# Attention value stage overlapped with transposes, AdaLN weight loads split into their own strands, and a retuned set of scheduler constants

A Trainium2 kernel in Tile, reviewed for correctness before it was run.

## The reference

~~~python
import math
import jax, jax.numpy as jnp
from jax import lax
import numpy as np
D_MODEL = 1024
BATCH = 1
SEQ = 512
DEPTH = 2
GRID_W = 64
CTX_LEN = 256
N_GROUPS = 4
GROUP_W = D_MODEL // N_GROUPS
HEADS = 4
HEAD_DIM = GROUP_W // HEADS
CHUNK = 128
DIFF_QK = HEAD_DIM // 2
ROT_HALF = DIFF_QK // 2
ROPE_THETA = 10000.0
Q_BLOCK = 128
D_FF = 2816
EPS = 1e-6
G_AU, G_AV, G_BX, G_BB, G_BC, G_CF, G_DQ, G_DK, G_DV = range(9)
IN_COLS = 9 * GROUP_W
KV_COL0 = G_DK * GROUP_W
kernel_name = 'hybrid_parallel_head_dit_block'
def rmsnorm(x, g=None):
    xf = x.astype(jnp.float32)
    y = xf * lax.rsqrt(jnp.mean(xf * xf, axis=-1, keepdims=True) + EPS)
    if g is not None:
        y = y * g.astype(jnp.float32)
    return y.astype(x.dtype)
def adaln_params(cvec, w_ada, b_ada):
    m = jax.nn.silu(cvec) @ w_ada + b_ada
    return jnp.split(m, 6, axis=-1)
def modulate(h, shift, scale):
    return h * (1 + scale) + shift
def group(z, i):
    return z[..., i * GROUP_W:(i + 1) * GROUP_W]
def dwconv3(x, w):
    xp = jnp.pad(x, ((0, 0), (1, 1), (0, 0)))
    return xp[:, :-2] * w[0] + xp[:, 1:-1] * w[1] + xp[:, 2:] * w[2]
def mixer_a(z, ws, bs):
    B, N, _ = z.shape
    u = jax.nn.gelu(group(z, G_AU))
    v = rmsnorm(jax.nn.gelu(group(z, G_AV)).reshape(B, N, HEADS, HEAD_DIM))
    v = v.reshape(B, N // CHUNK, CHUNK, HEADS, HEAD_DIM)
    mixed = jnp.einsum('hpq,bcqhd->bcphd', ws, v) + bs.T[:, :, None]
    return u * mixed.reshape(B, N, GROUP_W)
def mixer_b(z, w):
    return group(z, G_BB) * dwconv3(group(z, G_BC) * group(z, G_BX), w)
def mixer_c(z):
    B, N, _ = z.shape
    f = group(z, G_CF).reshape(B, N, HEADS, HEAD_DIM).astype(jnp.float32)
    F = jnp.fft.fft2(f, axes=(1, 3), norm='ortho').real
    return F.astype(z.dtype).reshape(B, N, GROUP_W)
def apply_rope_2d(t, ang_r, ang_c):
    def rot(u, ang):
        cos = jnp.cos(ang)[None, :, None, None, :].astype(u.dtype)
        sin = jnp.sin(ang)[None, :, None, None, :].astype(u.dtype)
        u1, u2 = u[..., :ROT_HALF // 2], u[..., ROT_HALF // 2:]
        return jnp.concatenate([u1 * cos - u2 * sin, u2 * cos + u1 * sin], axis=-1)
    return jnp.concatenate([rot(t[..., :ROT_HALF], ang_r), rot(t[..., ROT_HALF:], ang_c)], axis=-1)
def diff_attend(q, k, v, lam):
    s = jnp.einsum('bqhmd,bkhmd->bhmqk', q, k).astype(jnp.float32) * (DIFF_QK ** -0.5)
    p = jax.nn.softmax(s, axis=-1)
    a = p[:, :, 0] - lam * p[:, :, 1]
    return jnp.einsum('bhqk,bkhd->bqhd', a.astype(v.dtype), v)
def diff_out(o, g, lam_init):
    B, N = o.shape[0], o.shape[1]
    return (rmsnorm(o, g) * (1 - lam_init)).reshape(B, N, GROUP_W)
def conv_ffn(h, w_up, conv_w, w_down):
    up = h @ w_up
    a, b = up[..., :D_FF], up[..., D_FF:]
    return (jax.nn.silu(dwconv3(a, conv_w)) * b) @ w_down
def trunk_layer(x, xc, c, c_ctx, ang_r, ang_c, layer_idx, ctx_out,
                w_ada, b_ada, g1, g2, w_in, gm_ws, gm_bs, sc_w,
                lq1, lk1, lq2, lk2, subln_g, w_out, w_up, ffn_conv, w_down):
    B, N, _ = x.shape
    L = xc.shape[1]
    sh1, sc1, gt1, sh2, sc2, gt2 = [m[:, None, :] for m in adaln_params(c, w_ada, b_ada)]
    shc1, scc1, gtc1, shc2, scc2, gtc2 = adaln_params(c_ctx, w_ada, b_ada)
    lam_init = 0.8 - 0.6 * math.exp(-0.3 * layer_idx)
    f32 = jnp.float32
    lam = (jnp.exp(jnp.sum(lq1.astype(f32) * lk1.astype(f32)))
           - jnp.exp(jnp.sum(lq2.astype(f32) * lk2.astype(f32))) + lam_init)
    h = modulate(rmsnorm(x, g1), sh1, sc1)
    hc = modulate(rmsnorm(xc, g1), shc1, scc1)
    z = h @ w_in
    zc_kv = hc @ w_in[:, KV_COL0:]
    kc = zc_kv[..., :GROUP_W].reshape(B, L, HEADS, 2, DIFF_QK)
    vc = zc_kv[..., GROUP_W:].reshape(B, L, HEADS, HEAD_DIM)
    q = apply_rope_2d(group(z, G_DQ).reshape(B, N, HEADS, 2, DIFF_QK), ang_r, ang_c)
    k = apply_rope_2d(group(z, G_DK).reshape(B, N, HEADS, 2, DIFF_QK), ang_r, ang_c)
    v = group(z, G_DV).reshape(B, N, HEADS, HEAD_DIM)
    k_all = jnp.concatenate([kc, k], axis=1)
    v_all = jnp.concatenate([vc, v], axis=1)
    qb = q.reshape(B, N // Q_BLOCK, Q_BLOCK, HEADS, 2, DIFF_QK).swapaxes(0, 1)
    o = lax.map(lambda qi: diff_attend(qi, k_all, v_all, lam), qb)
    o = o.swapaxes(0, 1).reshape(B, N, HEADS, HEAD_DIM)
    mix = jnp.concatenate([mixer_a(z, gm_ws, gm_bs), mixer_b(z, sc_w), mixer_c(z),
                           diff_out(o, subln_g, lam_init)], axis=-1)
    x = x + gt1 * (mix @ w_out)
    x = x + gt2 * conv_ffn(modulate(rmsnorm(x, g2), sh2, sc2), w_up, ffn_conv, w_down)
    if not ctx_out:
        return x, None
    zc = hc @ w_in[:, :KV_COL0]
    qc = group(zc, G_DQ).reshape(B, L, HEADS, 2, DIFF_QK)
    oc = diff_attend(qc, kc, vc, lam)
    mixc = jnp.concatenate([mixer_a(zc, gm_ws, gm_bs), mixer_b(zc, sc_w), mixer_c(zc),
                            diff_out(oc, subln_g, lam_init)], axis=-1)
    xc = xc + gtc1 * (mixc @ w_out)
    xc = xc + gtc2 * conv_ffn(modulate(rmsnorm(xc, g2), shc2, scc2), w_up, ffn_conv, w_down)
    return x, xc
def setup_inputs(seed: int = 0) -> dict:
    key = jax.random.key(seed)
    ks = jax.random.split(key, 24)
    D = D_MODEL
    def nrm(k, shape, scale):
        return jax.random.normal(k, shape, jnp.float32) * scale
    return {
        'x': nrm(ks[0], (BATCH, SEQ, D), 1.0),
        'c': nrm(ks[1], (BATCH, D), 1.0),
        'ctx': nrm(ks[2], (BATCH, CTX_LEN, D), 1.0),
        'c_ctx': nrm(ks[3], (D,), 1.0),
        'w_ada': nrm(ks[4], (DEPTH, D, 6 * D), 0.5 * D ** -0.5),
        'b_ada': nrm(ks[5], (DEPTH, 6 * D), 0.02),
        'norm1_g': 1.0 + nrm(ks[6], (DEPTH, D), 0.02),
        'norm2_g': 1.0 + nrm(ks[7], (DEPTH, D), 0.02),
        'w_in': nrm(ks[8], (DEPTH, D, IN_COLS), D ** -0.5),
        'gmlp_ws': nrm(ks[9], (DEPTH, HEADS, CHUNK, CHUNK), CHUNK ** -0.5),
        'gmlp_bs': 1.0 + nrm(ks[10], (DEPTH, HEADS, CHUNK), 0.02),
        'sconv_w': nrm(ks[11], (DEPTH, 3, GROUP_W), 3 ** -0.5),
        'lambda_q1': nrm(ks[12], (DEPTH, DIFF_QK), 0.1),
        'lambda_k1': nrm(ks[13], (DEPTH, DIFF_QK), 0.1),
        'lambda_q2': nrm(ks[14], (DEPTH, DIFF_QK), 0.1),
        'lambda_k2': nrm(ks[15], (DEPTH, DIFF_QK), 0.1),
        'subln_g': 1.0 + nrm(ks[16], (DEPTH, HEAD_DIM), 0.02),
        'w_out': nrm(ks[17], (DEPTH, D, D), D ** -0.5),
        'ffn_w_up': nrm(ks[18], (DEPTH, D, 2 * D_FF), D ** -0.5),
        'ffn_conv_w': nrm(ks[19], (DEPTH, 3, D_FF), 3 ** -0.5),
        'ffn_w_down': nrm(ks[20], (DEPTH, D_FF, D), D_FF ** -0.5),
        'final_g': 1.0 + nrm(ks[21], (D,), 0.02),
    }
def reference(x, c, ctx, c_ctx, w_ada, b_ada, norm1_g, norm2_g, w_in, gmlp_ws, gmlp_bs,
              sconv_w, lambda_q1, lambda_k1, lambda_q2, lambda_k2, subln_g, w_out,
              ffn_w_up, ffn_conv_w, ffn_w_down, final_g):
    N = x.shape[1]
    ROWS = N // GRID_W
    row = jnp.broadcast_to(jnp.arange(ROWS, dtype=jnp.float32)[:, None], (ROWS, GRID_W)).reshape(-1)
    col = jnp.broadcast_to(jnp.arange(GRID_W, dtype=jnp.float32)[None, :], (ROWS, GRID_W)).reshape(-1)
    inv_freq = ROPE_THETA ** (-jnp.arange(0, ROT_HALF, 2, dtype=jnp.float32) / ROT_HALF)
    ang_r = row[:, None] * inv_freq
    ang_c = col[:, None] * inv_freq
    xc = ctx
    for l in range(DEPTH):
        x, xc = trunk_layer(
            x, xc, c, c_ctx, ang_r, ang_c, l, l < DEPTH - 1,
            w_ada[l], b_ada[l], norm1_g[l], norm2_g[l], w_in[l], gmlp_ws[l], gmlp_bs[l],
            sconv_w[l], lambda_q1[l], lambda_k1[l], lambda_q2[l], lambda_k2[l], subln_g[l],
            w_out[l], ffn_w_up[l], ffn_conv_w[l], ffn_w_down[l])
    return rmsnorm(x, final_g)
_drawn_inputs = setup_inputs
def setup_inputs(seed=0):
    import zlib
    import numpy as np
    out = dict(_drawn_inputs(seed))
    spreads = {}
    factors = {'norm1_g': 5.099,
     'norm2_g': 19.57,
     'gmlp_bs': 64.0,
     'lambda_q1': 8.0,
     'lambda_k1': 6.384,
     'lambda_q2': 8.0,
     'lambda_k2': 8.0,
     'subln_g': 200.0,
     'final_g': 20.601}
    for name, (base, spread) in spreads.items():
        noise = np.random.default_rng([zlib.crc32(name.encode()), seed]).standard_normal(out[name].shape)
        drawn = base * np.exp(spread * noise) if base else spread * noise
        out[name] = __import__('jax').numpy.asarray(drawn.astype(out[name].dtype))
    for name, factor in factors.items():
        out[name] = (out[name] * factor).astype(out[name].dtype)
    return out
~~~

## The kernel before

This version passed the check below.

Parts that the change does not touch are left out, as marked.

~~~python
import math
from contextlib import ExitStack
import numpy as np
import concourse.bass as bass
import concourse.tile as tile
from concourse import mybir
F32 = mybir.dt.float32
F32R = mybir.dt.float32r
AF = mybir.ActivationFunctionType
ALU = mybir.AluOpType
AX = mybir.AxisListType
PSUM = bass.MemoryType.PSUM
D = 1024
SEQ = 512
CTX = 256
TOK = SEQ + CTX
DEPTH = 2
HEADS = 4
HD = 64
DFF = 2816
NFF = DFF // 128
EPS = 1e-6
G_AU, G_AV, G_BX, G_BB, G_BC, G_CF, G_DQ, G_DK, G_DV = range(9)
LAT = (0, SEQ, 0)
CTXG = (SEQ, CTX, 1)
FFN_CHUNKS = [4] + [2] * 7 + [4]
SCALE = (HD // 2) ** -0.5
NDFT = 260
V_BADA = 0
V_G1 = 48
V_G2 = 56
V_SC = 64
V_FC = 70
V_BS = 136
V_SG = 140
V_LAM = 141
V_L = 269
V_FG = DEPTH * V_L
V_C = V_FG + 8
V_CC = V_C + 8
V_N = V_CC + 8
NS = 44
INF = float("inf")
SEM = 0.06
PEM = 0.06
def quads(l, f):
    return l in QUADS and f >= PLAIN[l]
def lam_init(l):
    return 0.8 - 0.6 * math.exp(-0.3 * l)
def span(ap):
    dims = ap.ap
    p0, lo = divmod(ap.offset, dims[0][0])
# ... lines 53 to 59 left out
TABLES = (AF.Exp, AF.Sqrt, AF.Silu, AF.Gelu_apprx_tanh)
TAB = 1.3
class Sched:
    BW = 390
    LAT = dict(sp=2.0, act=2.0, pool=3.0)
    def __init__(self, nc):
        self.nc = nc
        self.T = dict(pe=0.0, act=0.0, dve=0.0, pool=0.0, sp=0.0)
        self.dclk = 0.0
        self.port = 0.0
        self.now = 0.0
        self.busy = {}
        self.strands = []
        self.W, self.R = {}, {}
        self.table = None
        self.full = False
        self.count = 0
    def spawn(self, gen, prio):
        st = [prio, self.count, gen, None]
        self.count += 1
        self.strands.append(st)
        self.strands.sort(key=lambda s: s[:2])
        self._advance(st)
    def _advance(self, st):
        try:
            st[3] = next(st[2])
        except StopIteration:
            self.strands.remove(st)
    def _after(self, table, ap, e):
        name, lo, hi, p, q = span(ap)
        return max((r[4] + (SEM if r[5] != e else 0.0) for r in table.get(name, ())
                    if r[0] < hi and r[1] > lo and r[2] < q and r[3] > p), default=0.0)
    def _note(self, table, ap, t, e):
        name, lo, hi, p, q = span(ap)
        old = [r for r in table.get(name, ()) if not (lo <= r[0] and r[1] <= hi and p <= r[2] and r[3] <= q)]
        old.append((lo, hi, p, q, t, e))
        table[name] = old
    def _ready(self, req):
        if callable(req):
            return req()
        opts, outs, ins, lock = req
        t = [(max(self._deps(o[0], outs, ins) + (PEM if o[0] == "pe" else 0.0), self.T[o[0]],
                  self.port if o[0] in lock else 0.0), o[1]) for o in opts]
        return min(t, key=lambda v: v[0] + v[1])[0] if RDY else min(t)[0]
    def _deps(self, e, outs, ins):
        t = 0.0
        for i in ins:
            t = max(t, self._after(self.W, i, e))
        for o in outs:
            t = max(t, self._after(self.W, o, e), self._after(self.R, o, e))
        return t
    def run(self, until):
        while not until():
            best = None
            for st in self.strands:
                t = self._ready(st[3])
                if t <= self.now:
                    best = st
                    break
                if best is None or t < best[4]:
                    best = st[:4] + [t, st]
            if best is None:
# ... lines 122 to 127 left out
            self._advance(best)
    def op(self, opts, outs, ins, lock=()):
        yield opts, outs, ins, lock
        start = {o[0]: max(self.T[o[0]], self._deps(o[0], outs, ins), self.port if o[0] in lock else 0.0) for o in opts}
        e, cost, emit = min(opts, key=lambda o: start[o[0]] + o[1])[:3]
        for func in [o[3] for o in opts if o[0] == e and len(o) > 3 and o[3] in TABLES]:
            if func != self.table:
                self.table = func
                cost += TAB
        for full in [o[4] for o in opts if len(o) > 4]:
            if full != self.full:
                self.full = full
                cost += SWC
        end = start[e] + cost
        self.T[e] = end
        if e in lock:
            self.port = end
        self.busy[e] = self.busy.get(e, 0) + cost
        emit()
        for i in ins:
            name, *box = span(i)
            self.R.setdefault(name, []).append((*box, end, e))
        for o in outs:
            self._note(self.W, o, end, e)
    def dma(self, out, in_, queues=("sp",), as_=None):
        nc = self.nc
        eng = dict(sp=nc.sync, act=nc.scalar, pool=nc.gpsimd)
        cost = dict(sp=SPC, act=0.41, pool=0.55)
        sb = [ap for ap in (out, in_) if ap.space != bass.MemoryType.DRAM]
        outs = [out] if out.space != bass.MemoryType.DRAM else []
        ins = [in_] if in_.space != bass.MemoryType.DRAM else []
        n = 1
        for d in sb[0].shape:
            n *= d
        t0 = dict(self.T)
        yield from self.op([(q, cost[q], lambda q=q: eng[q].dma_start(*(as_ or (out, in_)))) for q in queues], outs, ins)
        e = next(q for q in queues if self.T[q] != t0[q])
        self.dclk = max(self.dclk, self.T[e]) + 4 * n / self.BW / 1e3
        t = self.dclk + self.LAT[e]
        for o in outs:
            self._note(self.W, o, t, "dma")
        for i in ins:
            self.R[i.tensor.name].append((*span(i)[1:], t, "dma"))
    def dma_add(self, out, in_):
        yield from self.op([("pool", 0.9, lambda: self.nc.gpsimd.dma_start(out, in_, accum_op=ALU.add))], [], [in_])
        n = 1
        for d in in_.shape:
            n *= d
        self.dclk = max(self.dclk, self.T["pool"]) + 8 * n / self.BW / 1e3
        self.R[in_.tensor.name].append((*span(in_)[1:], self.dclk + 4.0, "dma"))
    @staticmethod
    def n(ap):
        r = 1
        for d in ap.shape[1:]:
            r *= d
        return r
    def mms(self, items, more=False):
        def emit():
            for o, l, r, a, b in items:
                self.nc.tensor.matmul(o, l, r, start=a, stop=b, skip_group_check=more)
        cost = 0.0
        for o, l, r, a, b in items:
            c = max(0.06 if r.dtype == F32 else 0.111, self.n(r) * 0.000449 + 0.004)
            if r.dtype == F32:
                c *= 4 if self.n(l) > 64 else 2.245 if self.n(l) > 32 else 1.05
            cost += c
        yield from self.op([("pe", cost, emit, None, items[0][2].dtype == F32)], [i[0] for i in items[:1] + items[-1:]],
                           [ap for i in items for ap in i[1:3]])
    def trs(self, items, ident):
        def emit():
            for o, i in items:
                self.nc.tensor.transpose(o, i, ident)
        yield from self.op([("pe", 0.096 * len(items), emit, None, True)], [i[0] for i in items], [i[1] for i in items])
    def _act(self, out, in_, func, bias=None, scale=1.0, accum=None):
        k = {}
        ins = [in_]
        cost = 0.2 + self.n(in_) / 1200
        for key, v in (("bias", bias), ("scale", scale)):
            if v is None:
                continue
            k[key] = v
            if not isinstance(v, float):
                ins.append(v)
                cost += 0.05
        outs = [out]
        if accum is not None:
            k["accum_out"] = accum
            outs.append(accum)
            cost += 0.2
        return ("act", cost, lambda: self.nc.scalar.activation(out, in_, func, **k), func), outs, ins
    def act(self, *a, **k):
        o, outs, ins = self._act(*a, **k)
        yield from self.op([o], outs, ins)
    def copy(self, out, in_, eng=("act",)):
        n = self.n(in_)
        opts = []
# ... lines 224 to 228 left out
        yield from self.op(opts, [out], [in_])
    def tt(self, out, a, b, op, eng=("dve",)):
        n = self.n(out)
        opts = []
# ... lines 233 to 249 left out
    def ts(self, out, a, s1, s2, op0, op1=None):
# ... lines 251 to 253 left out
        yield from self.op([("dve", 0.15 + self.n(out) / (1920 if fast else 960),
                             lambda: self.nc.vector.tensor_scalar(out, a, s1, s2, op0=op0, **k))], [out], ins)
    def scale(self, out, a, s, eng):
        n = self.n(out)
        opts = dict(act=0.28 + n / 1200, dve=0.15 + n / (960 if a.space == bass.MemoryType.PSUM else 1920),
# ... lines 259 to 262 left out
        yield from self.op([(e, opts[e], emit[e]) for e in eng], [out], [a, s], ("pool",))
    def vec(self, cost, emit, outs, ins):
        yield from self.op([("dve", cost, emit)], outs, ins)
    def recip(self, out, in_):
        yield from self.vec(0.15 + self.n(in_) * 6.2e-3, lambda: self.nc.vector.reciprocal(out, in_), [out], [in_])
    def reduce(self, out, in_, op):
        yield from self.vec(0.157 + self.n(in_) / 960,
                            lambda: self.nc.vector.tensor_reduce(out, in_, axis=AX.X, op=op), [out], [in_])
    def split(self, hi, lo, src, cp=("act",), sub=None):
        if sub is None:
            sub = ("dve",) if src.space == bass.MemoryType.PSUM else ("dve", "pool")
# ... lines 274 to 281 left out
class Slots:
# ... lines 283 to 297 left out
    def get(self, name, dt=F32, keep=0):
# ... lines 299 to 302 left out
        t = f[2].tile(self.shape, dt, tag=self.tag, name=name, **self.kw)
# ... lines 304 to 357 left out
def build(tc, a, out):
    nc = tc.nc
    es = ExitStack()
    with es:
        const = es.enter_context(tc.tile_pool(name="const", bufs=1))
        WRP = es.enter_context(tc.tile_pool(name="WR", bufs=NWR))
        WHP = es.enter_context(tc.tile_pool(name="WH", bufs=NWH))
        sm = es.enter_context(tc.tile_pool(name="sm", bufs=8))
        SP = es.enter_context(tc.tile_pool(name="S", bufs=NS))
        PP = es.enter_context(tc.tile_pool(name="P", bufs=1, space=PSUM))
        dram = es.enter_context(tc.tile_pool(name="dram", bufs=1, space=bass.MemoryType.DRAM))
        es.enter_context(tc.manual_schedule())
        K = Sched(nc)
        S = Slots(K, SP, [128, TOK], "s", NS)
        P = Banks(K, PP.tile([128, 4096], F32, name="banks"))
        WR = Slots(K, WRP, [128, 4 * NDFT], "wr", NWR)
        WHI = Slots(K, WHP, [128, 4 * NDFT], "wh", NWH)
        WLO = Slots(K, WHP, [128, 4 * NDFT], "wl", NWH)
        extra = []
        def open_extra():
            pool = tc.tile_pool(name="SX", bufs=NX)
# ... lines 379 to 387 left out
        def small(name, n):
            return sm.tile([128, n], F32, tag=f"sm{n}", name=name, bufs=2 if n > 64 else 6)
        xd = dram.tile([8, 128, SEQ], F32, name="xd")
        xacc = [dram.tile([8, 128, TOK], F32, name=f"xacc{l}") for l in range(DEPTH)]
        vec = const.tile([128, V_N], F32, name="vec")
        mats = const.tile([128, 200], F32, name="mats")
        ident, total, total2 = mats[:, 0:128], mats[:, 128:160], mats[:, 160:192]
        row = [mats[:, 192 + q:193 + q] for q in range(8)]
        d64 = (const.tile([128, 256], F32R, name="d64h"), const.tile([128, 256], F32R, name="d64l"))
        mhalf = const.tile([128, 12], F32, name="mhalf")
        nc.vector.memset(mhalf, -0.5)
        eps = const.tile([128, 1], F32, name="eps")
        nc.vector.memset(eps, EPS)
        sl = const.tile([128, 8, 32], F32, name="sl")
        nc.vector.memset(sl, 0.0)
        ada = [const.tile([128, 48, 2], F32, name=f"ada{l}") for l in range(DEPTH)]
        acol = {(l, w): const.tile([128, 8, 2], F32, name=f"acol{l}{w}") for l in range(DEPTH) for w in range(2)}
        neglam = [const.tile([128, 1], F32, name=f"neglam{l}") for l in range(DEPTH)]
        gcol = [const.tile([128, 1], F32, name=f"gcol{l}") for l in range(DEPTH)]
# ... lines 407 to 529 left out
        def unit(key):
            assert order[asked[0]] == key, (order[asked[0]], key)
            asked[0] += 1
            yield from K.when(lambda: key in units)
            return units.pop(key)
        def unit_done(*us):
            for hi, lo in us:
                WHI.put(hi)
                WLO.put(lo)
        def bias(l, j0, n):
            return vec[:, l * V_L + V_BADA + j0:l * V_L + V_BADA + j0 + n].unsqueeze(2).to_broadcast([128, n, 2])
        def ada_blocks(l, js, nv, AR, silu, junk):
            for j in js:
                w = yield from AR.get("adaw")
                yield from K.dma(w, a["w_adaT"][l, j])
                if l and ADAG:
                    yield from K.when(lambda: len(units) >= ADAG and not state.get("norm"))
                for v in range(nv):
                    d = ada[l][:, j, v:v + 1]
                    yield from K.stt(w if v == nv - 1 else junk, w, 1.0, silu[:, v, :], ALU.mult, ALU.mult, accum=d)
                AR.put(w)
                d = ada[l][:, j:j + 1, 0:nv]
                yield from K.tt(d, d, bias(l, j, 1)[:, :, 0:nv], ALU.add)
                done_ada.add((l, j))
        def ada_pair(raw, jj, keep=0):
            p = yield from P.get("adap", 1, keep=KF())
            yield from K.mms([(p[32 * (k % 4):32 * (k % 4) + 32, 0:256], sl[:, k, :],
                               raw[k // 3][:, 256 * (k % 3):256 * (k % 3) + 256], k < 4, k >= 4) for k in range(8)])
            S.put(*raw)
            row = yield from S.get("adarow")
            yield from K.copy(row[:, 0:256], p[:, 0:256], ("act", "dve"))
            yield from K.trs([(p[:, 256 + 128 * i:384 + 128 * i], row[:, 128 * i:128 * i + 128]) for i in range(2)], ident)
            S.put(row)
            js = slice(jj[0], jj[1] + 1, jj[1] - jj[0])
            d = ada[0][:, js, :]
            yield from K.reduce(d, p[:, 256:512].rearrange("p (i r c) -> p i c r", i=2, r=4)[:, :, 0:2, :], ALU.add)
            P.put(p)
            yield from K.tt(d, d, vec[:, V_BADA + js.start:V_BADA + js.stop:js.step].unsqueeze(2).to_broadcast([128, 2, 2]),
                            ALU.add)
            done_ada.update((0, j) for j in jj)
        def load_pair(b, keep=0):
            raw = []
            for i in range(3):
                n = 768 if i < 2 else 512
                w = yield from S.get("adaw", keep=keep)
                yield from K.dma(w[:, 0:n], a["w_ada0"][b, i][:, 0:n])
                raw.append(w)
            return raw
        done_ada = set()
        def gt(l, which, j, v):
            return ada[l][:, 8 * which + j, v:v + 1]
        def make_a(l, which, nv=2):
            g0 = l * V_L + (V_G1 if which == 0 else V_G2)
            s0 = 8 if which == 0 else 32
            yield from K.stt(acol[l, which][:, :, 0:nv], ada[l][:, s0:s0 + 8, 0:nv], 1.0,
                             vec[:, g0:g0 + 8].unsqueeze(2).to_broadcast([128, 8, nv]), ALU.add, ALU.mult)
            done_ada.add((l, "a", which))
        def sumsq(x, ss, j, g, eng=("dve", "pool")):
            c = slice(g[0], g[0] + g[1])
            if j == 0:
                yield from K.act(ss[:, c], x[j][:, c], AF.Square)
            else:
# ... lines 592 to 594 left out
                S.put(sq)
        def rstd_of(r, ss, groups, scale, heads=False):
            tot, parts = (total2, 2) if heads else (total, 1)
            m = 128 // parts
# ... lines 599 to 612 left out
        def make_h(l, which, j, x, r, h, groups, keep=False):
            A = acol[l, which]
# ... lines 615 to 683 left out
        def rope(p, groups, res, key):
            T = TOK if len(groups) == 2 else SEQ
# ... lines 686 to 700 left out
            S.put(y)
            res[key] = (hi, lo, T)
        tabs = {}
        def rope_tables():
            if not tabs:
                tabs["busy"] = True
                yield from K.when(lambda: state.get("pairs") == 8)
                tabs["cos"] = yield from S.get("cos")
                yield from K.dma(tabs["cos"][:, 0:SEQ], a["cos"], ("pool",))
                tabs["sin"] = yield from S.get("sin")
                yield from K.dma(tabs["sin"][:, 0:SEQ], a["sin"], ("pool",))
            yield from K.when(lambda: "sin" in tabs)
            return tabs["cos"], tabs["sin"]
        def stack(hl, order, r):
            st = yield from S.get("stk", F32R, keep=KA)
            w = hl[2]
            if STK2:
                for o in range(2):
                    src = hl[o][32 * r:32 * r + 32, 0:w].bitcast(F32)
                    if order[1]:
                        whole, at = st[:, 0:w], st[:, 0:w].rearrange("(a b p) w -> b p a w", a=2, b=2)[o]
                    else:
                        whole = st[64 * o:64 * o + 64, 0:w]
                        at = whole.rearrange("(a p) w -> p a w", a=2)
                    yield from K.dma(whole.bitcast(F32), src, STKQ, (at.bitcast(F32), src.unsqueeze(1).to_broadcast([32, 2, w])))
                return st
            for i, o in enumerate(order):
                yield from K.dma(st[32 * i:32 * i + 32, 0:w].bitcast(F32), hl[o][32 * r:32 * r + 32, 0:w].bitcast(F32),
                                 STKQ)
            return st
        def make_stacks(res, stk):
            for t in range(2):
                yield from K.when(lambda: (t, "q") in res and (t, "k") in res)
                hq, hk = res[t, "q"], res[t, "k"]
                for hh in range(2):
                    yield from K.when(lambda: len(stk) < 2)
                    got = []
                    for r in (2 * hh, 2 * hh + 1):
# ... lines 739 to 742 left out
                S.put(*hq[:2], *hk[:2])
        def scores(l, h, qt, kts, sk, res):
            full = len(kts) == 6
            mx, nm, s = small("mx", 2), small("nm", 2), small("s", 2)
# ... lines 747 to 771 left out
            K.spawn(combine(l, pm, pc, s, c, res, qt), PCMB[l])
        def combine(l, pm, pc, s, c, res, qt):
            yield from K.recip(s, s)
            yield from K.tt(c, s[:, 1:2], neglam[l], ALU.mult)
            yield from K.scale(pm[0], pm[0], s[:, 0:1], SCQ)
            yield from K.stt(pm[0], pm[1], c, pm[0], ALU.mult, ALU.add)
            if pc is None:
                S.put(pm[1])
            res[qt] = (pm[0], pc if pc is not None else pm[0])
        def attend(l, with_ctx, stk, v2, oTs, aq):
            for h in range(HEADS):
                yield from K.when(lambda: h in stk)
                for qt in range(6 if with_ctx else 4):
                    kts = list(range(6)) if qt < 4 else [4, 5]
                    yield from K.when(lambda: len(aq) < NAQ)
                    res = {}
                    aq.append((h, qt, kts, res))
                    yield from scores(l, h, qt, kts, stk[h], res)
                for q, k in stk.pop(h):
                    S.put(q, k)
        def attend_v(l, with_ctx, v2, oTs, aq, grp, mix):
            for h in range(HEADS):
                if h % 2 == 0:
                    oT = yield from S.get("oT")
                for qp in range(3 if with_ctx else 2):
                    yield from K.when(lambda: len(aq) >= 2 and all(j[3] for j in aq[0:2]))
                    j0, j1 = aq[0], aq[1]
                    kts = j0[2]
                    aa = [j[3][j[1]] for j in (j0, j1)]
                    at = []
                    for g0 in range(0, len(kts), 3):
                        sub = kts[g0:g0 + 3]
                        t = yield from S.get("aT")
                        tp = yield from P.get("T", (len(sub) + 1) // 2, keep=0)
                        yield from K.trs([(tp[:, 256 * i + 128 * q:256 * i + 128 * q + 128],
                                           aa[q][0][:, 128 * (g0 + i):128 * (g0 + i) + 128])
                                          for i in range(len(sub)) for q in range(2)], ident)
                        w = 256 * len(sub)
                        yield from K.copy(t[:, 0:w], tp[:, 0:w], ("act", "dve"))
                        P.put(tp)
                        at += [(kt, t, 256 * i) for i, kt in enumerate(sub)]
                    S.put(aa[0][1], aa[1][1])
                    del aq[0:2]
                    o = yield from P.get("O", 1, keep=0)
                    for part in [at] if AVALL else [at[i:i + 2] for i in range(0, len(at), 2)]:
                        yield from K.mms([(o[64 * (kt % 2):64 * (kt % 2) + 64, 0:256],
                                           v2[h // 2][:, 128 * kt + 64 * (h % 2):128 * kt + 64 * (h % 2) + 64],
                                           t[:, c0:c0 + 256], kt - kts[0] < 2, kt > kts[-1] - 2) for kt, t, c0 in part])
                    own = slice(64 * (h % 2), 64 * (h % 2) + 64)
                    oth = slice(64 - 64 * (h % 2), 128 - 64 * (h % 2))
                    tmp = small("otmp", 256)
                    yield from K.copy(tmp[own], o[own, 0:256], ("act", "dve"))
                    dst = oT[own, 256 * qp:256 * qp + 256]
                    yield from K.tt(dst, o[oth, 0:256], tmp[own], ALU.add)
                    P.put(o)
                    S.put(*{id(x[1]): x[1] for x in at}.values())
                if h % 2:
                    S.put(v2[h // 2])
                    oTs[h // 2] = oT
            state["attention"] = False
            for t in range(2):
                K.spawn(attend_out(l, t, oTs[t], grp, mix), 1)
        def attend_out(l, t, oT, groups, mix):
            w = TOK if len(groups) == 2 else SEQ
            sq = yield from S.get("osq")
            yield from K.act(sq[:, 0:w], oT[:, 0:w], AF.Square)
            r = yield from S.get("orstd")
            yield from rstd_of(r, sq, groups, 1.0 / HD, True)
            S.put(sq)
            yield from K.stt(oT[:, 0:w], oT[:, 0:w], gcol[l], r[:, 0:w], ALU.mult, ALU.mult)
            S.put(r)
            yield from put_mix(mix, 6 + t, oT, w)
        def put_mix(mix, j, y, T):
            yield from K.when(lambda: state.get("h_free") or j == 7)
            hi = yield from S.get("mhi", F32R, keep=KM)
            lo = yield from S.get("mlo", F32R, keep=KM)
            yield from K.split(hi[:, 0:T], lo[:, 0:T], y[:, 0:T], ("act", "dve"))
            S.put(y)
            mix[j] = (hi, lo)
        def conv3(y, src, c, w, groups):
            ln = TOK if len(groups) == 2 else SEQ
            yield from K.act(y[:, 0:ln], src[:, 0:ln], AF.Copy, scale=vec[:, c + w:c + w + 1])
            for c0, n, _ in groups:
                yield from K.stt(y[:, c0 + 1:c0 + n], src[:, c0:c0 + n - 1], vec[:, c:c + 1], y[:, c0 + 1:c0 + n],
                                 ALU.mult, ALU.add)
                yield from K.stt(y[:, c0:c0 + n - 1], src[:, c0 + 1:c0 + n], vec[:, c + 2 * w:c + 2 * w + 1],
                                 y[:, c0:c0 + n - 1], ALU.mult, ALU.add)
        def put_v2(p, toks, v2):
            n = len(toks)
            for u in range(2):
# ... lines 862 to 864 left out
            P.put(p)
        def keep_raw(p, n, raw, key):
            y = yield from S.get("au" if key[0] == "u" else "av", keep=KM)
            yield from K.copy(y[:, 0:n], p[:, 0:n], ("act", "dve"))
            P.put(p)
            raw[key] = (y, n)
        def gelus(raw, uu, vv, nt):
            yield from K.when(lambda: len(raw) == 2 * nt)
            ys = [y[:, 0:n] for y, n in raw.values()]
            def emit():
                for y in ys:
                    nc.scalar.activation(y, y, AF.Gelu_apprx_tanh)
# ... lines 877 to 900 left out
        def mixer_a(l, trip, uu, vv, T, mix):
# ... lines 902 to 940 left out
            for u in range(2):
                yield from put_mix(mix, u, ms[u], T)
        def bx_copy(p, T, res, u):
            t = yield from S.get("bx", keep=KM)
            yield from K.copy(t[:, 0:T], p[:, 0:T], ("act", "dve"))
# ... lines 946 to 962 left out
        def cf_fold(p, groups, fz, u):
            T = groups[-1][0] + groups[-1][1]
# ... lines 965 to 1046 left out
        def start():
# ... lines 1048 to 1055 left out
            state["x"] = x
            if START != 1:
                raw0[0] = yield from load_pair(0)
            if START == 0:
                raw0[1] = yield from load_pair(1)
            K.spawn(load_units(), 3)
            K.spawn(split_units(), 2)
            K.spawn(split_lows(), 2)
            K.spawn(start_stats(x), 1)
            K.spawn(start_blocks(x, raw0), 1)
            yield from K.when(lambda: state.get("loaded", 0) >= 3)
            for j in range(2 if START == 0 else 1, 8):
                yield from K.when(lambda: j < state.get("blocks", 0) + 5)
                raw0[j] = yield from load_pair(j)
            state["pairs"] = 8
        def start_consts():
            yield from K.dma(vec, a["vec"], ("act",))
            yield from K.dma(mats, a["mats"], ("act",))
            yield from K.act(sl[:, :, 0], vec[:, V_C:V_C + 8], AF.Silu)
            yield from K.act(sl[:, :, 1], vec[:, V_CC:V_CC + 8], AF.Silu)
            if START:
                yield from K.act(neglam[0], eps, AF.Sqrt)
            d64f = yield from S.get("d64f")
            yield from K.dma(d64f[:, 0:256], a["d64"], ("pool",))
            yield from K.split(d64[0], d64[1], d64f[:, 0:256])
            S.put(d64f)
# ... lines 1082 to 1135 left out
        def layer(l):
# ... lines 1137 to 1139 left out
            T = SEQ if last else TOK
            NT = T // 128
# ... lines 1142 to 1155 left out
            dv = []
            def values(toks_list, last):
                for i in range(0 if dv else 2):
                    w = yield from unit(f"w{l}.{G_DV}.{i}")
                    dv.append(w)
                while len(v2) < 2:
                    t = yield from S.get("v2")
                    v2.append(t)
                for toks in toks_list:
                    p = yield from proj_tok(dv, h, toks)
                    K.spawn(put_v2(p, toks, v2), 1)
                if last:
                    unit_done(*dv)
            def context_values():
                yield from K.when(lambda: all((k, CTXG[0]) in h.done for k in range(8)))
                yield from values([[4, 5]], False)
            pp = yield from batch_t(keys, h, [both] if l == 0 else [[CTXG], [LAT]] if ENDCTX else [[LAT], [CTXG]], [grp, both, grp],
                                    context_values if ENDCTX else second_q)
            K.spawn(rope(pp[0], grp, res, (0, "q")), 1)
            K.spawn(rope(pp[1], both, res, (0, "k")), 1)
            K.spawn(bx_copy(pp[2], T, xs, 0), 1)
            K.spawn(make_stacks(res, stk), 1)
            if l == 0:
                yield from second_q()
                K.spawn(lambdas(), 1)
            if l == 0:
                def later():
                    for i in range(12):
                        raw = yield from load_pair(8 + i, KM)
                        yield from ada_pair(raw, (16 + 2 * i, 17 + 2 * i), 1)
                    yield from make_a(0, 1)
                K.spawn(later(), PLATER)
            def tok_group(g, toks_list, post):
                ws = []
                for i in range(2):
                    w = yield from unit(f"w{l}.{g}.{i}")
                    ws.append(w)
                for i, toks in enumerate(toks_list):
                    p = yield from proj_tok(ws, h, toks)
                    K.spawn(post(p, i, toks), 1)
                unit_done(*ws)
            yield from values([[0, 1, 2, 3]] if l and ENDCTX else [[0, 1, 2, 3], [4, 5]], True)
            if l and ENDCTX:
                yield from second_q()
            state["attention"] = True
            K.spawn(attend(l, not last, stk, v2, oTs, aq), PATT[l])
            K.spawn(attend_v(l, not last, v2, oTs, aq, grp, mix), PATV[l])
            yield from tok_group(G_AU, trip, lambda p, i, toks: keep_raw(p, 256 * len(toks), gl, ("u", i)))
            yield from tok_group(G_AV, trip, lambda p, i, toks: keep_raw(p, 256 * len(toks), gl, ("v", i)))
# ... lines 1205 to 1229 left out
            for j in range(8):
                t = yield from S.get(f"x{j}")
                yield from K.dma(t[:, 0:T], xd[j] if last else a["xT"][j], ("pool",))
                x.append(t)
            def add_x(p, j, which, groups, put=True):
                base = groups[0][0]
                for c0, n, v in groups:
# ... lines 1237 to 1251 left out
            halves = [(0, SEQ // 2, 0), (SEQ // 2, SEQ // 2, 0)] if last else [CTXG, LAT]
            def final_pass(keys, ops, which, after, order):
                ws = []
                for key in keys:
# ... lines 1256 to 1299 left out
            wholes = {}
            def whole(t, b, j, g):
                c = slice(g[0], g[0] + g[1])
                yield from K.act(b[:, c], t[:, c], AF.Identity, bias=gt(l, 3, j, g[2]))
                S.put(t)
                wholes.setdefault(j, []).append(b)
            def after_mid(gi, g, r):
# ... lines 1307 to 1319 left out
                if gi == 1:
                    state["mid"] = True
                    state["norm"] = False
            yield from final_pass([f"wo{l}.1.{j}" for j in range(4)], mix[4:8], 2, after_mid, halves)
            mix = None
            quad_b, quad_t = {}, {}
            if not last:
                def next_ada():
                    yield from K.when(lambda: state.get("mid"))
                    yield from close_extra()
                    cm = tc.tile_pool(name="AR", bufs=1)
                    pool = cm.__enter__()
                    silu = pool.tile([128, 2, 1024], F32, tag="silu", name="silu")
                    junk = pool.tile([128, 1024], F32, tag="junk", name="junk")
                    AR = Slots(K, pool, [128, 1024], "ar", 2, bufs=2)
                    yield from K.dma(silu, a["cc"], ("pool",))
                    yield from K.act(silu, silu, AF.Silu)
                    yield from ada_blocks(0, range(40, 48), 2, AR, silu, junk)
                    yield from K.when(lambda: "free" in quad_t)
                    def rest():
                        yield from ada_blocks(1, range(16), 2, AR, silu, junk)
                        yield from make_a(1, 0)
                        yield from ada_blocks(1, range(16, 48), 1, AR, silu, junk)
                        yield from make_a(1, 1, 1)
                        cm.__exit__(None, None, None)
# ... lines 1345 to 1356 left out
            H = T // 2
# ... lines 1358 to 1440 left out
            def quad_a(f):
# ... lines 1442 to 1457 left out
                return post
            def gate(src, f):
                y = yield from S.get("fy")
                yield from conv3(y, src, l * V_L + V_FC + f, NFF, grp)
# ... lines 1462 to 1554 left out
            def after_last(gi, g, r):
# ... lines 1556 to 1564 left out
                else:
# ... lines 1566 to 1568 left out
                    if g == LAT:
                        for j in range(8):
                            yield from K.dma(xd[j], x[j][:, 0:SEQ], XDQ)
                        S.put(*x)
                        state["norm"] = False
                    S.put(r)
            if not last:
                state["h"] = hn
            yield from final_pass([f"dn{l}.{di[0] + u}" for u in range(4)], [hidf[q] for q in prev], 5, after_last, halves if last or ENDCTX else [LAT, CTXG])
        def main():
            for l in range(DEPTH):
                yield from layer(l)
        open_extra()
        K.spawn(start_consts(), 0)
        K.spawn(start(), 0)
        K.spawn(main(), 2)
        K.run(lambda: state.get("out") == 2)
        extra[0].__exit__(None, None, None)
QUADS = (0, 1)
SPC = 0.36
BACT = False
PRF = (1, 1)
MB0 = 3
AVALL = True
SWC = 0.09
RDY = False
PB = 1
LAZY = False
START = 0
STK2 = False
EARLY = True
RLQ = ('pool',)
ADAG = 0
PLAIN = (4, 6)
PADA = 2
ENDCTX = False
LA = 4
NWH = 5
XDQ = ('pool',)
WLP = 1
WLA = 1
WLU = 10
MB = 4
PMC = (1.6, 0.9)
PATT = (1, 0.8)
PATV = (0.9, 1)
PGM = (0.8, 1)
PCMB = (1.1, 1.1)
STKQ = ('sp', 'pool')
KEEP = 1
NAQ = 5
KM = 4
KA = 2
NX = 5
PLATER = 1.8
NWR = 4
SCQ = ('act', 'pool')
EVQ = ('act',)
ZT = [(g, t) for g in (G_DQ, G_DK, G_BX, G_BC, G_BB, G_CF) for t in range(2)]
def zt_index(g, t):
    return ZT.index((g, t))
def tables():
    n = np.arange(SEQ)
    row = (n // 64).astype(np.float32)
# ... lines 1633 to 1660 left out
    return {"cos": np.tile(cos, (4, 1)), "sin": np.tile(sin, (4, 1)), "dft": dft.reshape(128, 4 * NDFT),
# ... lines 1662 to 1713 left out
def kernel(**inputs):
# ... lines 1715 to 1720 left out
    for name, arr in laid.items():
        arrays[f"in_{name}"] = arr
        aps[name] = nc.dram_tensor(f"in_{name}", arr.shape, F32, kind="ExternalInput").ap()
    out = nc.dram_tensor("out_0", (8, 128, SEQ), F32, kind="ExternalOutput").ap()
# ... lines 1725 to 1730 left out
~~~

## The change

The value matmuls of one query pair are held back and issued together with the next pair's transposes, so the tensor engine need not wait for the copies out of PSUM. Evacuation of the value result moves to its own strand. AdaLN weight loads run ahead of their consumers in separate strands, and the cost model gains extra latency terms for those loads. The readiness rule, priorities, queues and look-ahead constants are retuned to the new structure.

~~~diff
--- before.py
+++ after.py
@@ -72,8 +72,9 @@
         self.strands = []
         self.W, self.R = {}, {}
         self.table = None
         self.full = False
+        self.strict = True
         self.count = 0
     def spawn(self, gen, prio):
         st = [prio, self.count, gen, None]
         self.count += 1
@@ -99,9 +100,9 @@
             return req()
         opts, outs, ins, lock = req
         t = [(max(self._deps(o[0], outs, ins) + (PEM if o[0] == "pe" else 0.0), self.T[o[0]],
                   self.port if o[0] in lock else 0.0), o[1]) for o in opts]
-        return min(t, key=lambda v: v[0] + v[1])[0] if RDY else min(t)[0]
+        return min(t, key=lambda v: v[0] + v[1])[0] if RDY or (STRICT and self.strict) else min(t)[0]
     def _deps(self, e, outs, ins):
         t = 0.0
         for i in ins:
             t = max(t, self._after(self.W, i, e))
@@ -148,9 +149,9 @@
             name, *box = span(i)
             self.R.setdefault(name, []).append((*box, end, e))
         for o in outs:
             self._note(self.W, o, end, e)
-    def dma(self, out, in_, queues=("sp",), as_=None):
+    def dma(self, out, in_, queues=("sp",), late=0.0):
         nc = self.nc
         eng = dict(sp=nc.sync, act=nc.scalar, pool=nc.gpsimd)
         cost = dict(sp=SPC, act=0.41, pool=0.55)
         sb = [ap for ap in (out, in_) if ap.space != bass.MemoryType.DRAM]
@@ -159,14 +160,16 @@
         n = 1
         for d in sb[0].shape:
             n *= d
         t0 = dict(self.T)
-        yield from self.op([(q, cost[q], lambda q=q: eng[q].dma_start(*(as_ or (out, in_)))) for q in queues], outs, ins)
+        yield from self.op([(q, cost[q], lambda q=q: eng[q].dma_start(out, in_)) for q in queues], outs, ins)
         e = next(q for q in queues if self.T[q] != t0[q])
         self.dclk = max(self.dclk, self.T[e]) + 4 * n / self.BW / 1e3
         t = self.dclk + self.LAT[e]
+        if e == "sp":
+            t += LSP
         for o in outs:
-            self._note(self.W, o, t, "dma")
+            self._note(self.W, o, t + late, "dma")
         for i in ins:
             self.R[i.tensor.name].append((*span(i)[1:], t, "dma"))
     def dma_add(self, out, in_):
         yield from self.op([("pool", 0.9, lambda: self.nc.gpsimd.dma_start(out, in_, accum_op=ALU.add))], [], [in_])
@@ -197,8 +200,17 @@
         def emit():
             for o, i in items:
                 self.nc.tensor.transpose(o, i, ident)
         yield from self.op([("pe", 0.096 * len(items), emit, None, True)], [i[0] for i in items], [i[1] for i in items])
+    def mms_trs(self, items, turned, ident):
+        def emit():
+            for o, l, r, a, b in items:
+                self.nc.tensor.matmul(o, l, r, start=a, stop=b)
+            for o, i in turned:
+                self.nc.tensor.transpose(o, i, ident)
+        cost = sum(max(0.06, self.n(i[2]) * 0.000449 + 0.004) * 2.245 for i in items) + 0.096 * len(turned)
+        yield from self.op([("pe", cost, emit, None, True)], [i[0] for i in items[:1] + items[-1:]] + [i[0] for i in turned],
+                           [ap for i in items for ap in i[1:3]] + [i[1] for i in turned])
     def _act(self, out, in_, func, bias=None, scale=1.0, accum=None):
         k = {}
         ins = [in_]
         cost = 0.2 + self.n(in_) / 1200
@@ -538,11 +550,18 @@
                 WLO.put(lo)
         def bias(l, j0, n):
             return vec[:, l * V_L + V_BADA + j0:l * V_L + V_BADA + j0 + n].unsqueeze(2).to_broadcast([128, n, 2])
         def ada_blocks(l, js, nv, AR, silu, junk):
+            ready = []
+            def loads():
+                for j in js:
+                    w = yield from AR.get("adaw")
+                    yield from K.dma(w, a["w_adaT"][l, j], ADQ, late=ADL)
+                    ready.append(w)
+            K.spawn(loads(), PAL)
             for j in js:
-                w = yield from AR.get("adaw")
-                yield from K.dma(w, a["w_adaT"][l, j])
+                yield from K.when(lambda: ready)
+                w = ready.pop(0)
                 if l and ADAG:
                     yield from K.when(lambda: len(units) >= ADAG and not state.get("norm"))
                 for v in range(nv):
                     d = ada[l][:, j, v:v + 1]
@@ -571,9 +590,9 @@
             raw = []
             for i in range(3):
                 n = 768 if i < 2 else 512
                 w = yield from S.get("adaw", keep=keep)
-                yield from K.dma(w[:, 0:n], a["w_ada0"][b, i][:, 0:n])
+                yield from K.dma(w[:, 0:n], a["w_ada0"][b, i][:, 0:n], late=PDL if b >= 8 else 0.0)
                 raw.append(w)
             return raw
         done_ada = set()
         def gt(l, which, j, v):
@@ -713,18 +732,8 @@
             return tabs["cos"], tabs["sin"]
         def stack(hl, order, r):
             st = yield from S.get("stk", F32R, keep=KA)
             w = hl[2]
-            if STK2:
-                for o in range(2):
-                    src = hl[o][32 * r:32 * r + 32, 0:w].bitcast(F32)
-                    if order[1]:
-                        whole, at = st[:, 0:w], st[:, 0:w].rearrange("(a b p) w -> b p a w", a=2, b=2)[o]
-                    else:
-                        whole = st[64 * o:64 * o + 64, 0:w]
-                        at = whole.rearrange("(a p) w -> p a w", a=2)
-                    yield from K.dma(whole.bitcast(F32), src, STKQ, (at.bitcast(F32), src.unsqueeze(1).to_broadcast([32, 2, w])))
-                return st
             for i, o in enumerate(order):
                 yield from K.dma(st[32 * i:32 * i + 32, 0:w].bitcast(F32), hl[o][32 * r:32 * r + 32, 0:w].bitcast(F32),
                                  STKQ)
             return st
@@ -789,12 +798,38 @@
                     yield from scores(l, h, qt, kts, stk[h], res)
                 for q, k in stk.pop(h):
                     S.put(q, k)
         def attend_v(l, with_ctx, v2, oTs, aq, grp, mix):
+            waiting = []
+            nq = 3 if with_ctx else 2
+            def finish(h, qp, o, oT, at):
+                own = slice(64 * (h % 2), 64 * (h % 2) + 64)
+                oth = slice(64 - 64 * (h % 2), 128 - 64 * (h % 2))
+                tmp = small("otmp", 256)
+                yield from K.copy(tmp[own], o[own, 0:256], ("act", "dve"))
+                dst = oT[own, 256 * qp:256 * qp + 256]
+                yield from K.tt(dst, o[oth, 0:256], tmp[own], ALU.add)
+                P.put(o)
+                S.put(*{id(x[1]): x[1] for x in at}.values())
+                if h % 2 and qp == nq - 1:
+                    S.put(v2[h // 2])
+                    oTs[h // 2] = oT
+            def values_of(turned):
+                if not waiting:
+                    if turned:
+                        yield from K.trs(turned, ident)
+                    return
+                h, qp, oT, kts, at = waiting.pop(0)
+                o = yield from P.get("O", 1, keep=0)
+                items = [(o[64 * (kt % 2):64 * (kt % 2) + 64, 0:256],
+                          v2[h // 2][:, 128 * kt + 64 * (h % 2):128 * kt + 64 * (h % 2) + 64],
+                          t[:, c0:c0 + 256], kt - kts[0] < 2, kt > kts[-1] - 2) for kt, t, c0 in at]
+                yield from K.mms_trs(items, turned, ident)
+                K.spawn(finish(h, qp, o, oT, at), PATV[l])
             for h in range(HEADS):
                 if h % 2 == 0:
                     oT = yield from S.get("oT")
-                for qp in range(3 if with_ctx else 2):
+                for qp in range(nq):
                     yield from K.when(lambda: len(aq) >= 2 and all(j[3] for j in aq[0:2]))
                     j0, j1 = aq[0], aq[1]
                     kts = j0[2]
                     aa = [j[3][j[1]] for j in (j0, j1)]
@@ -802,33 +837,20 @@
                     for g0 in range(0, len(kts), 3):
                         sub = kts[g0:g0 + 3]
                         t = yield from S.get("aT")
                         tp = yield from P.get("T", (len(sub) + 1) // 2, keep=0)
-                        yield from K.trs([(tp[:, 256 * i + 128 * q:256 * i + 128 * q + 128],
-                                           aa[q][0][:, 128 * (g0 + i):128 * (g0 + i) + 128])
-                                          for i in range(len(sub)) for q in range(2)], ident)
+                        yield from values_of([(tp[:, 256 * i + 128 * q:256 * i + 128 * q + 128],
+                                               aa[q][0][:, 128 * (g0 + i):128 * (g0 + i) + 128])
+                                              for i in range(len(sub)) for q in range(2)])
                         w = 256 * len(sub)
                         yield from K.copy(t[:, 0:w], tp[:, 0:w], ("act", "dve"))
                         P.put(tp)
                         at += [(kt, t, 256 * i) for i, kt in enumerate(sub)]
                     S.put(aa[0][1], aa[1][1])
                     del aq[0:2]
-                    o = yield from P.get("O", 1, keep=0)
-                    for part in [at] if AVALL else [at[i:i + 2] for i in range(0, len(at), 2)]:
-                        yield from K.mms([(o[64 * (kt % 2):64 * (kt % 2) + 64, 0:256],
-                                           v2[h // 2][:, 128 * kt + 64 * (h % 2):128 * kt + 64 * (h % 2) + 64],
-                                           t[:, c0:c0 + 256], kt - kts[0] < 2, kt > kts[-1] - 2) for kt, t, c0 in part])
-                    own = slice(64 * (h % 2), 64 * (h % 2) + 64)
-                    oth = slice(64 - 64 * (h % 2), 128 - 64 * (h % 2))
-                    tmp = small("otmp", 256)
-                    yield from K.copy(tmp[own], o[own, 0:256], ("act", "dve"))
-                    dst = oT[own, 256 * qp:256 * qp + 256]
-                    yield from K.tt(dst, o[oth, 0:256], tmp[own], ALU.add)
-                    P.put(o)
-                    S.put(*{id(x[1]): x[1] for x in at}.values())
-                if h % 2:
-                    S.put(v2[h // 2])
-                    oTs[h // 2] = oT
+                    waiting.append((h, qp, oT, kts, at))
+            yield from values_of([])
+            yield from K.when(lambda: len(oTs) == 2)
             state["attention"] = False
             for t in range(2):
                 K.spawn(attend_out(l, t, oTs[t], grp, mix), 1)
         def attend_out(l, t, oT, groups, mix):
@@ -1067,8 +1089,9 @@
             for j in range(2 if START == 0 else 1, 8):
                 yield from K.when(lambda: j < state.get("blocks", 0) + 5)
                 raw0[j] = yield from load_pair(j)
             state["pairs"] = 8
+            K.strict = False
         def start_consts():
             yield from K.dma(vec, a["vec"], ("act",))
             yield from K.dma(mats, a["mats"], ("act",))
             yield from K.act(sl[:, :, 0], vec[:, V_C:V_C + 8], AF.Silu)
@@ -1173,19 +1196,29 @@
                                     context_values if ENDCTX else second_q)
             K.spawn(rope(pp[0], grp, res, (0, "q")), 1)
             K.spawn(rope(pp[1], both, res, (0, "k")), 1)
             K.spawn(bx_copy(pp[2], T, xs, 0), 1)
-            K.spawn(make_stacks(res, stk), 1)
+            if l:
+                K.spawn(make_stacks(res, stk), 1)
             if l == 0:
                 yield from second_q()
                 K.spawn(lambdas(), 1)
             if l == 0:
+                ahead = []
+                def later_loads():
+                    for i in range(12):
+                        yield from K.when(lambda: len(ahead) < NPF)
+                        raw = yield from load_pair(8 + i, KM)
+                        ahead.append(raw)
+                K.spawn(later_loads(), PLOAD)
                 def later():
                     for i in range(12):
-                        raw = yield from load_pair(8 + i, KM)
+                        yield from K.when(lambda: ahead)
+                        raw = ahead.pop(0)
                         yield from ada_pair(raw, (16 + 2 * i, 17 + 2 * i), 1)
                     yield from make_a(0, 1)
                 K.spawn(later(), PLATER)
+                K.spawn(make_stacks(res, stk), 1)
             def tok_group(g, toks_list, post):
                 ws = []
                 for i in range(2):
                     w = yield from unit(f"w{l}.{g}.{i}")
@@ -1330,9 +1363,9 @@
                     cm = tc.tile_pool(name="AR", bufs=1)
                     pool = cm.__enter__()
                     silu = pool.tile([128, 2, 1024], F32, tag="silu", name="silu")
                     junk = pool.tile([128, 1024], F32, tag="junk", name="junk")
-                    AR = Slots(K, pool, [128, 1024], "ar", 2, bufs=2)
+                    AR = Slots(K, pool, [128, 1024], "ar", NAR, bufs=NAR)
                     yield from K.dma(silu, a["cc"], ("pool",))
                     yield from K.act(silu, silu, AF.Silu)
                     yield from ada_blocks(0, range(40, 48), 2, AR, silu, junk)
                     yield from K.when(lambda: "free" in quad_t)
@@ -1584,44 +1617,52 @@
         K.spawn(main(), 2)
         K.run(lambda: state.get("out") == 2)
         extra[0].__exit__(None, None, None)
 QUADS = (0, 1)
-SPC = 0.36
-BACT = False
-PRF = (1, 1)
+SPC = 0.62
+LSP = 1.0
+ADL = 5.0
+ADQ = ('pool',)
+NAR = 2
+PDL = 2.0
+NPF = 1
+PLOAD = 2
+STRICT = True
+PAL = 3.5
+BACT = True
+PRF = (1.5, 2.5)
 MB0 = 3
 AVALL = True
 SWC = 0.09
-RDY = False
-PB = 1
-LAZY = False
-START = 0
-STK2 = False
+RDY = True
+PB = 0.9
+LAZY = True
+START = 2
 EARLY = True
-RLQ = ('pool',)
-ADAG = 0
+RLQ = ('sp',)
+ADAG = 2
 PLAIN = (4, 6)
 PADA = 2
 ENDCTX = False
-LA = 4
+LA = 3
 NWH = 5
 XDQ = ('pool',)
 WLP = 1
-WLA = 1
+WLA = 2
 WLU = 10
 MB = 4
-PMC = (1.6, 0.9)
-PATT = (1, 0.8)
-PATV = (0.9, 1)
-PGM = (0.8, 1)
-PCMB = (1.1, 1.1)
-STKQ = ('sp', 'pool')
+PMC = (1, 1.6)
+PATT = (1, 1)
+PATV = (1.1, 0.9)
+PGM = (1, 1)
+PCMB = (1.1, 1)
+STKQ = ('act', 'pool')
 KEEP = 1
-NAQ = 5
-KM = 4
+NAQ = 6
+KM = 3
 KA = 2
 NX = 5
-PLATER = 1.8
+PLATER = 0.5
 NWR = 4
 SCQ = ('act', 'pool')
 EVQ = ('act',)
 ZT = [(g, t) for g in (G_DQ, G_DK, G_BX, G_BC, G_BB, G_CF) for t in range(2)]
~~~

## The check

The check is the build for the chip, then a run in the instruction-level simulator with its race detector on. The run must end, and the outputs must be finite and agree with the reference within bounds. The ways it can end:

A. it passes
B. a data race: two accesses to the same memory (SBUF, PSUM or DRAM) that nothing orders, a PSUM bank conflict among them
C. a semaphore race: a wait that different increments can meet, or an increment or clear that is not ordered with a wait and can change what the wait sees
D. deadlock or hang: instructions wait on each other for ever, whether the build finds the cycle, the simulator stops, or the run times out
E. NaN or inf turns up in an output or on the way
F. wrong values: finite, but they differ from the reference by more than the check allows
G. a read of memory that was never written or still holds another tile's data, or an access out of bounds
H. the build refuses the kernel: no space, an operand or instruction that the hardware rules do not allow, or a check of the builder such as low-precision accumulation
I. the chip stops the program with an error

## The review, before the run

The kernel emits instructions in the order that `Sched` picks, and Tile derives the semaphores from that order. Cost-model values (`SPC`, `LSP`, `late=`) can only change the order and which of the offered engines, queues, slots or banks is taken. So the risks are a consumer emitted before its producer, a slot or bank that is never freed, and shared state of the new strands.

**Value pipeline.**
- `waiting` holds at most one entry. Each query pair appends once, and the first `values_of` of the next pair pops it.
- With six key tiles there are two transpose groups, and the second finds `waiting` empty and issues `K.trs`. The context pair has one group, which pops once. The final `values_of([])` drains the last entry, so nothing is lost.
- `values_of` unpacks its own `h, qp, oT, kts, at`, and `finish` takes arguments. No loop variable is captured late.
- Matmul indices and start/stop flags are unchanged. The even and odd key tiles still accumulate on partitions 0–63 and 64–127 of one bank, which are separate quadrants. The PSUM page of the Trainium skill makes such groups independent. The transposes go to the banks of `tp`, not to `o`.

**Lifetimes.**
- `S.put(aa[0][1], aa[1][1])` follows the emission of every transpose that reads those tiles.
- The `aT` tiles are put back in `finish`, after the matmuls were emitted.
- `S.put(v2[h // 2])` runs in the last `finish` of an odd head. By then all matmuls on that tile are out, because `waiting` is served in order.

**Publishing `oT`.**
- `oTs[h // 2] = oT` depends only on the last `finish`, not on a count of finishes. An overtaken earlier `finish` would leave columns of `oT` unwritten.
- All finishes share one priority and older strands win ties. Both steps use the same engines, and spawns are at least a transpose-and-copy round apart. An overtake needs an older `tt` to become ready later than a younger one, which these costs do not produce.
- `K.when(lambda: len(oTs) == 2)` needs `oTs` to be a dict. The indexed assignment in the old code suggests that.

**Unmanaged small tiles.**
- `small("otmp", 256)` has `bufs=2` and does not go through `Slots`. Formerly one was live; now several finishes can overlap.
- A build-time slot deadlock needs a third `copy` emitted before either of the first two `tt` instructions. That means VectorE refusing a 0.4 µs operation for about two full iterations while the `aT` copies still proceed.
- The `sm2` tag has six slots for `mx`, `nm`, `s` and the `cmid` of `cf_fold`. With `NAQ` 6 an extreme backlog of combines could overfill it, but 5 could already do so. In layer 1, `PCMB` now equals `PATT`.

**Banks.** `attend_v` now holds up to two `T` banks while it asks for one `O` bank, three of eight. `O` is requested with `keep=0`. Its holder `finish` needs no further bank or `S` slot. A cycle would need the other banks held by strands that are blocked themselves, for example on `S`.

**AdaLN loads.**
- `loads()` takes `AR` slots, the consumer pops `ready` in order, and `AR.put(w)` frees the slot. Eight loads meet eight pops, likewise 16 and 32. All finish before `cm.__exit__`.
- `later_loads` runs 12 times against 12 pops. At most 3 + 3 `S` tiles are held with `NPF = 1`.
- `ADAG = 2` turns on the wait for `len(units) >= ADAG and not state.get("norm")`. There are five unit slots, and `norm` is cleared after the LAT group and in `after_mid`.

**Queues.** The `act` and `pool` stack copies are plain fp32 bitcasts on both sides, so no cast reaches the hardware queue. The DRAM tiles come from a Tile pool, which orders their accesses.

**Numerics.** The arithmetic is the same except under `BACT`, where `b1` and `b2` come from `whole` and no longer from adding `hi` and `lo`. `neglam[0]` now gets a dummy `Sqrt` value first. `lambdas()` is spawned before `attend` at equal priority, so the real value comes well ahead of the first combine.

The place that deserves the least trust is the concurrent `finish` strands with two unguarded `otmp` slots, together with the held `T` banks.

Chances: A 0.74, B 0.02, C 0.01, D 0.11, E 0.02, F 0.04, G 0.03, H 0.02, I 0.01.

Forecast: A.

## The result

The version passed the check. It also gave the right result on a Trainium2 chip.

## Which parts matter

Each of these was run through the same check:

- the change without its part at lines 1177 to 1334 (from `K.spawn(make_stacks(res, stk), 1)`) of the kernel before: passed the check

## Why

**The deferred value stage.** The main change holds one pair's value matmuls back until the next pair's transposes. `waiting.append((h, qp, oT, kts, at))` runs once per query pair. `waiting.pop(0)` runs in the first `values_of` of the next pair, and the last entry is drained by `yield from values_of([])`. In layer 0 that is 4 heads × 3 pairs = 12 appends and 12 pops; in layer 1 it is 8 and 8. A pair of six key tiles calls `values_of` twice, and the second call falls into `if not waiting` and issues only transposes.

**Matmul before evacuation.** `K.spawn(finish(h, qp, o, oT, at), PATV[l])` stands after `yield from K.mms_trs(items, turned, ident)`. The copy out of `o` is therefore always emitted after the matmuls that fill it. Spawning first would let the copy read a bank before its matmuls.

**Lifetime of the transposed tiles.** The deferred matmuls read `t` one pair later. Their `S.put(*{id(x[1]): x[1] for x in at}.values())` moved into `finish`, as did the release of `v2[h // 2]`. Leaving either put at its old place would offer the slot to another tile while a matmul still needed it.

**Flags and partitions.** `kt - kts[0] < 2` starts one group on each half of `o`, at partitions 0–63 and 64–127. These are different quadrants, so by the PSUM page of the Trainium skill neither start clears the other's bits. For key tiles 0–5 or 4–5, the first and last items lie on the lower and upper half. The outputs that `mms_trs` reports thus cover both halves.

**Banks.** A transpose tile of three key tiles is 768 columns, hence two banks. `P.get("O", 1, keep=0)` is now asked for while those two are held, which is new. In the code order of `finish`, the holder of an `O` bank needs `otmp`, ScalarE or VectorE, then `P.put(o)`; it asks for no further bank.

**End of attention.** `yield from K.when(lambda: len(oTs) == 2)` keeps `attend_out` from taking `oTs[t]` before the last `finish` has published it. Without it, the spawn loop could run while that `finish` is still pending.

**AdaLN loads.** `loads()` appends to `ready` in order of `js` and the consumer pops in the same order: 8, 16 and 32 times. The pool is closed after the last of them. In layer 0, `later_loads` appends 12 and `later` pops 12.

**Constants.** With `START = 2` the loop begins at 1 after `raw0[0]` is loaded, so eight pairs are still loaded. With `RDY = True` the test `RDY or (STRICT and self.strict)` is always true, so the new `strict` flag has no effect here. `NAR = 2` equals the old literal.

**What the runs decide.** The whole change passes and is right on the chip. Leaving out the part at lines 1177 to 1334 also passes, so the prefetch of the later AdaLN pairs and the later spawn of `make_stacks` are not needed for a correct result.

**What stays open.**
- Whether `finish` strands overtake each other, or need a third `otmp` buffer too early, is settled by the order the cost model picks. No printed line forbids it. Other values of the constants are not run with the new structure.
- The setting of `norm` and the bodies of `load_units`, `lambdas`, `Slots` and `Banks` are left out. That `ADAG = 2` and the slot counts suffice is known only from the pass, which shows no margin.
- The new version without the deferral, and each constant alone, are not run.

## On a chip

The check's race detector covers PSUM bank conflicts. For the chip, the Trainium skill's page "PSUM — Partial Sum Buffer" says that two engines on one bank and quadrant at once raise an error and that accumulation bits persist from earlier kernels. The value matmuls meet the second point with their start flags, and the chip run gave the right result. How well modelled costs such as `SPC` and `LSP` match chip time is shown by nothing here.

## The review in hindsight

The forecast of A was right. The step that decided it was following `waiting` through one append and one pop per pair, together with placing each `put` after the matmuls that read the tile.

Some steps were weaker than they read. "Both steps use the same engines" is not exact: the copy may go to ScalarE or VectorE, chosen anew for each `finish`. The claim that no overtake occurs therefore rests on the emitted order, not on a line. "the real value comes well ahead of the first combine" rests on spawn order and priority alone, while the body of `lambdas` is left out.

The review also passed over three things that the printed code settles: with `RDY = True` the `strict` flag changes nothing, `START = 2` still loads eight pairs, and `NAR = 2` leaves the slot count as it was. Naming the two `otmp` buffers as the least guarded place was sound. The pass shows only that this emitted order did not run into it.

## What to carry to other kernels

When a consumer is deferred by one trip, count appends against pops including the final drain, and check that every release of its operands moved with it. Check that the strand which reads the result is spawned after the producing instruction is emitted, or waits for it with `K.when`. Where two accumulation groups that each set a start flag are open at once in a PSUM bank, confirm that they lie in different quadrants. When many tuning constants change at once, work out which ones still alter the code's path before weighing their risk.
